# A change to a kernel

A Trainium2 kernel in Tile. Each change is traced through the code before it is run; then its result is given, and at the end why.

## The inputs

From the reference program:

~~~python
D_MODEL = 1024
BATCH = 1
SEQ = 256
DEPTH = 2
GDN_HEADS = 8
GDN_DK = 128
GDN_DV = 128
GDN_QK = GDN_HEADS * GDN_DK
GDN_WIDTH = GDN_HEADS * GDN_DV
GDN_CONV_CH = 2 * GDN_QK + GDN_WIDTH
CONV_WIDTH = 5
CHUNK = 64
DIFF_HEADS = 8
DIFF_DH = 64
DIFF_DV = 2 * DIFF_DH
DIFF_QK = DIFF_HEADS * 2 * DIFF_DH
DIFF_WIDTH = DIFF_HEADS * DIFF_DV
Q_BLOCK = 128
ROPE_THETA = 500000.0
ROPE_DIM = DIFF_DH // 4
EPS = 1e-6
_SEG = (GDN_QK, GDN_QK, GDN_WIDTH, 4 * GDN_HEADS, GDN_WIDTH,
        DIFF_QK, DIFF_QK, DIFF_WIDTH, DIFF_WIDTH, D_MODEL, D_MODEL)
N_IN = sum(_SEG)
SPLIT_IDX = tuple(sum(_SEG[:i + 1]) for i in range(len(_SEG) - 1))
kernel_name = "hybrid_gdn_diffattn_gated_merge_encoder"
_drawn_inputs = setup_inputs
def setup_inputs(seed: int = 0) -> dict:
    key = jax.random.key(seed)
    ks = jax.random.split(key, 16)
    f32 = jnp.float32
    x = jax.random.normal(ks[0], (BATCH, SEQ, D_MODEL), f32)
    positions = (jnp.arange(SEQ, dtype=jnp.int32)[None, :]
                 + jax.random.randint(ks[1], (BATCH, 1), 0, 4096, dtype=jnp.int32))
    norm_w = 1.0 + 0.02 * jax.random.normal(ks[2], (DEPTH, D_MODEL), f32)
    w_in = jax.random.normal(ks[3], (DEPTH, D_MODEL, N_IN), f32) * D_MODEL ** -0.5
    conv_w = jax.random.normal(ks[4], (DEPTH, CONV_WIDTH, GDN_CONV_CH), f32) * CONV_WIDTH ** -0.5
    a_log = jnp.log(jax.random.uniform(ks[5], (DEPTH, 2, GDN_HEADS), f32, 1.0, 16.0))
    dt = jnp.exp(jax.random.uniform(ks[6], (DEPTH, 2, GDN_HEADS), f32, math.log(1e-3), math.log(1e-1)))
    dt_bias = dt + jnp.log(-jnp.expm1(-dt))
    gdn_norm_w = 1.0 + 0.02 * jax.random.normal(ks[7], (DEPTH, GDN_DV), f32)
    diff_lambda = 0.1 * jax.random.normal(ks[8], (DEPTH, 4, DIFF_DH), f32)
    diff_subln_w = 1.0 + 0.02 * jax.random.normal(ks[9], (DEPTH, DIFF_DV), f32)
    w_pa = jax.random.normal(ks[10], (DEPTH, GDN_WIDTH, D_MODEL), f32) * GDN_WIDTH ** -0.5
    w_pb = jax.random.normal(ks[11], (DEPTH, DIFF_WIDTH, D_MODEL), f32) * DIFF_WIDTH ** -0.5
    w_out = jax.random.normal(ks[12], (DEPTH, D_MODEL, D_MODEL), f32) * D_MODEL ** -0.5
    final_norm_w = 1.0 + 0.02 * jax.random.normal(ks[13], (D_MODEL,), f32)
    return {"x": x, "positions": positions, "norm_w": norm_w, "w_in": w_in, "conv_w": conv_w,
            "a_log": a_log, "dt_bias": dt_bias, "gdn_norm_w": gdn_norm_w,
            "diff_lambda": diff_lambda, "diff_subln_w": diff_subln_w, "w_pa": w_pa,
            "w_pb": w_pb, "w_out": w_out, "final_norm_w": final_norm_w}
def setup_inputs(seed=0):
    import zlib
    import numpy as np
    out = dict(_drawn_inputs(seed))
    spreads = {}
    factors = {'norm_w': 2.785,
     'gdn_norm_w': 6.407,
     'diff_lambda': 3.625,
     'diff_subln_w': 8.0,
     'final_norm_w': 2.739}
    for name, (base, spread) in spreads.items():
        noise = np.random.default_rng([zlib.crc32(name.encode()), seed]).standard_normal(out[name].shape)
        drawn = base * np.exp(spread * noise) if base else spread * noise
        out[name] = __import__('jax').numpy.asarray(drawn.astype(out[name].dtype))
    for name, factor in factors.items():
        out[name] = (out[name] * factor).astype(out[name].dtype)
    return out
~~~

## The kernel

This version passes the check below. Parts that the changes do not touch are left out, as marked.

~~~python
import math
from contextlib import ExitStack, nullcontext
import concourse.bass as bass
import concourse.tile as tile
from concourse import mybir
from concourse._compat import with_exitstack
F32 = mybir.dt.float32
F32R = mybir.dt.float32r
I32 = mybir.dt.int32
AF = mybir.ActivationFunctionType
ALU = mybir.AluOpType
AX = mybir.AxisListType
PSUM = bass.MemoryType.PSUM
DRAM = bass.MemoryType.DRAM
P = 128
DM = 1024
KT = DM // P
SEQ = 256
NM = SEQ // P
DEPTH = 2
NH = 8
TAPS = 5
DH = 64
RD = 8
EPS = 1e-6
HP = None
WARM = 1
BIG = -1.0e30
INV_FREQ = [
# ... lines 30 to 38 left out
TWO_PI_A = 6.28125
TWO_PI_B = 1.93500518798828125e-3
TWO_PI_C = 2.0 * math.pi - TWO_PI_A - TWO_PI_B
C_QA, C_KA, C_VA, C_AB, C_ZA = 0, 1024, 2048, 3072, 3104
C_QB, C_KB, C_VB, C_ZB, C_GA, C_GB = 4128, 5152, 6176, 7200, 8224, 9248
# ... lines 44 to 62 left out
):
    nc = tc.nc
    V, S, G, T = nc.vector, nc.scalar, nc.gpsimd, nc.tensor
    def pool(name, bufs=1, space=None):
        kw = {} if space is None else {"space": space}
        return ctx.enter_context(tc.tile_pool(name=name, bufs=bufs, **kw))
    const = pool("const")
    wpool = pool("wpool")
    big = pool("big")
    work = pool("work", 2)
# ... lines 73 to 77 left out
    def bank(name):
        return ps_m.tile([P, 512], F32, tag="m", name=name)
    def banks2(name):
        return [ps_p.tile([P, 512], F32, tag="p", name=f"{name}{i}") for i in range(2)]
    def bank_c(name):
        return ps_c.tile([P, 512], F32, tag="c", name=name)
    def mid(ap, n):
        return ap.unsqueeze(1).to_broadcast([ap.shape[0], n] + list(ap.shape[1:]))
    def last(ap, n):
        return ap.unsqueeze(ap.ndim).to_broadcast(list(ap.shape) + [n])
    mark = {}
    ident = const.tile([P, P], F32, name="ident")
    tri = const.tile([P, 2, P], F32, name="tri")
# ... lines 91 to 93 left out
    id2 = const.tile([64, 32], F32, name="id2")
# ... lines 95 to 99 left out
    mhalf = const.tile([P, 16], F32, name="mhalf")
    phalf = const.tile([P, 16], F32, name="phalf")
    G.memset(mhalf, -0.5)
    G.memset(phalf, 0.5)
    pos_i = const.tile([P, NM], I32, name="pos_i")
    with nc.allow_non_contiguous_dma(reason="one position per partition"):
        G.dma_start(out=pos_i, in_=positions.rearrange("o (m p) -> p (o m)", p=P))
    def e4(name, tag):
        return [big.tile([P, NM, 512], F32, tag=tag, name=f"{name}_{i}", bufs=2) for i in range(2)]
    def heads4(ap):
        return ap.rearrange("p (h e) -> p h e", e=P)
    def rsqrt_rows(dst, src, scale, n, power=None):
        pre = small.tile([P, 16], F32, tag="rspre", name="rspre")
        G.tensor_scalar(pre[:, :n], src, scale, EPS, ALU.mult, ALU.add)
        mark["pow"] = G.tensor_tensor(dst, pre[:, :n], (power or mhalf)[:, :n], ALU.pow).ins
    def norm_row(w_row, nm):
        row = work.tile([P, DM], F32, tag="w4c", name=f"wr_{nm}", bufs=3)
        nc.scalar.dma_start(out=row[0:1, :], in_=w_row.unsqueeze(0))
        wb = [bank(f"wb_{nm}{i}") for i in range(2)]
        for i in range(2):
            T.matmul(wb[i], tri[0:1, 0, :], row[0:1, 512 * i : 512 * i + 512], start=True, stop=True)
        return wb
    def norm_weights(w_row, nm):
        wb = work.tile([P, DM], F32, tag="w4c", name=f"wb_{nm}", bufs=3)
        nc.sync.dma_start(out=wb, in_=w_row.partition_broadcast(P))
        return [wb[:, :512], wb[:, 512:]]
    def norm_tiles(nm, m):
        return (work.tile([P, DM], F32, tag="w4c", name=f"h_{nm}{m}", bufs=3),
                small.tile([P, 1], F32, tag="xr", name=f"xr_{nm}{m}"),
                small.tile([P, 2], F32, tag="xss", name=f"xss_{nm}{m}"))
    def norm_factor(xt_, m, h, r, ss, halves_):
        for i in halves_:
            sq = S.activation(h[:, 512 * i : 512 * i + 512], xt_[i][:, m, :], AF.Square,
                              accum_out=ss[:, i : i + 1]).ins
        V.tensor_tensor(r, ss[:, 0:1], ss[:, 1:2], ALU.add)
        rsqrt_rows(r, r, 1.0 / DM, 1)
        return sq
    def normed(xt_, wb, m, nm, after=None):
        h, r, ss = norm_tiles(nm, m)
        sq = norm_factor(xt_, m, h, r, ss, range(2))
        for i in range(2):
            cs = slice(512 * i, 512 * i + 512)
            with behind(after):
                hh = V.scalar_tensor_tensor(h[:, cs], xt_[i][:, m, :], r, wb[i],
                                            ALU.mult, ALU.mult).ins
        mark["norm", m] = sq, hh
        return h
    def split_T(dst, src, m, nm, bank=bank, w=None):
        pt = bank(f"pt_{nm}{m}")
        for j in range(4):
            tr = T.transpose(pt[:, j * P : (j + 1) * P], src[:, j, :], ident).ins
        mark["turn"] = tr
        ptv = pt.rearrange("p (j t) -> p j t", j=4)
        hi = dst[:, 0, :, m * P : (m + 1) * P]
        lo = dst[:, 1, :, m * P : (m + 1) * P]
        if w is None:
            a_ = S.copy(hi, ptv).ins
            mark["split"] = a_, V.tensor_tensor(lo, ptv, hi.bitcast(F32), ALU.subtract).ins
        else:
            S.activation(hi, ptv, AF.Copy, scale=w)
            V.scalar_tensor_tensor(lo, ptv, w, hi.bitcast(F32), ALU.mult, ALU.subtract)
    def pair(nm):
        return [big.tile([P, 2, 4, SEQ], F32R, tag="p8", name=f"{nm}_{i}", bufs=4) for i in range(2)]
    def behind(ins):
        return nullcontext() if ins is None else tc.issue_after(ins)
    def weights(w, c0, n, nm, homes=(None,) * 4, ahead=True, later=None, spare=()):
        for kp in range(4):
            act, dve = (later or {}).get(kp, (None, None))
            with tc.high_priority(offset=HP) if ahead and homes[kp] is None else nullcontext():
                if homes[kp] is not None:
                    hi, lo = homes[kp][:, 0], homes[kp][:, 1]
                else:
                    hi = wpool.tile([P, 2, 512], F32R, tag="hi", name=f"hi_{nm}{kp}", bufs=2)
                    lo = wpool.tile([P, 2, 512], F32R, tag="lo", name=f"lo_{nm}{kp}", bufs=2)
                if kp in spare:
                    raw = work.tile([P, 2, 512], F32, tag="w4a", name=f"raw_{nm}{kp}", bufs=2)
                else:
                    raw = wpool.tile([P, 2, 512], F32, tag="raw", name=f"raw_{nm}{kp}", bufs=3)
                nc.sync.dma_start(
                    out=raw[:, :, :n],
                    in_=w[kp * 256 : (kp + 1) * 256, c0 : c0 + n].rearrange("(k p) c -> p k c", p=P))
                with behind(act):
                    S.copy(hi[:, :, :n], raw[:, :, :n])
                with behind(dve):
                    V.tensor_tensor(lo[:, :, :n], raw[:, :, :n], hi[:, :, :n].bitcast(F32),
                                    ALU.subtract)
            for k in range(2):
                yield 2 * kp + k, hi[:, k, :n], lo[:, k, :n]
    def proj_tm(act, w, c0, n, evac, nm, places=(None,) * 4):
        accs = banks2(f"pp_{nm}")
        for kt, hi, lo in weights(w, c0, n, nm, places):
            for m in range(NM):
                ts_ = slice(m * P, (m + 1) * P)
                o = accs[m][:, :n]
                T.matmul(o, act[kt // 4][:, 0, kt % 4, ts_], hi, start=kt == 0, stop=False)
                T.matmul(o, act[kt // 4][:, 0, kt % 4, ts_], lo, start=False, stop=False)
                mark["proj"] = T.matmul(o, act[kt // 4][:, 1, kt % 4, ts_], hi, start=False,
                                        stop=kt == KT - 1).ins
        for m in range(NM):
            evac(m, accs[m][:, :n])
    def homes(tags, nm):
        for tag, n in tags:
            t_ = big.tile([P, n, 2, 2, 512], F32R, tag=tag, name=f"w{tag}_{nm}")
            for k in range(n):
                yield t_[:, k]
    def proj_by_tile(act, w, c0, evac, nm, places, later=None, turn=None, spare=(), between=None):
        accs = banks2(f"pp_{nm}")
        ws = []
        parts = weights(w, c0, 512, nm, places, ahead=False, later=later, spare=spare)
        if between is None:
            ws.extend(parts)
        for m in range(NM):
            ts_ = slice(m * P, (m + 1) * P)
            o = accs[m]
            for kt in range(KT):
                if len(ws) == kt:
                    if kt == 2:
                        between()
                    ws.append(next(parts))
                hi, lo = ws[kt][1:]
                if kt == 6 and turn and turn(m):
                    mark["proj"] = turn(m)
                ah, al = (act[kt // 4][:, part, kt % 4, ts_] for part in range(2))
                for a_, w_ in ((ah, hi), (ah, lo), (al, hi)):
                    with behind(mark.get("proj")):
                        mark["proj"] = T.matmul(o, a_, w_, start=kt == 0 and a_ is ah and w_ is hi,
                                                stop=kt == KT - 1 and a_ is al).ins
            evac(m, o)
            yield
    def proj_fm(act, w, c0, evac, nm):
        accs = [a.rearrange("p (b t) -> p b t", b=2) for a in banks2(f"pf_{nm}")]
        for kt, hi, lo in weights(w, c0, 512, nm, later=mark.pop("later", None)):
            for b in range(4):
                cs = slice(b * P, (b + 1) * P)
# ... lines 234 to 245 left out
    halves = (slice(0, 64), slice(64, P))
    def silu2(dst, ps):
        S.activation(dst, ps, AF.Tanh, scale=0.5)
        V.scalar_tensor_tensor(dst, dst, 1.0, ps, ALU.add, ALU.mult)
    def srcdst(d, mm):
        return (2 * mm, 2 * mm + 1) if d == 0 else (2 * mm + 1, 2 * mm)
    U_ = big.tile([P, 2, 16, P], F32, name="U_")
    zeros = U_[:, 0, 0:4, :].rearrange("p t i -> p (t i)")
# ... lines 254 to 263 left out
    def prenorm(m, xt_, wb_, l_, after=None):
        h = normed(xt_, wb_, m, f"n{l_}", after)
        for i in range(2):
            split_T(hT[i], heads4(h[:, 512 * i : 512 * i + 512]), m, f"h{l_}{i}", bank_c)
            mark["turn", m, i], mark["split", m, i] = mark["turn"], mark["split"]
    hT = pair("hT0")
    prenorm(0, xt, wb, 0)
    for l in range(DEPTH):
        lam0 = 0.8 - 0.6 * math.exp(-0.3 * l)
        wl = w_in[l]
        vb = e4(f"vb{l}", "ev")
        def evac_v(i):
            def evac(m, ps):
                S.copy(vb[i][:, m, :], ps)
            return evac
        places = list(homes((("A", 1), ("ktm", 1), ("vtm", 1), ("B", 1)), f"vb{l}"))
        later, between = {}, None
        if l == 0:
            def between():
                prenorm(1, xt, wb, 0, mark["split", 0, 1][1])
                for kp in range(1, 4):
                    later[kp] = None, mark["norm", 1][1]
        else:
            later = {2: mark["norm", 0], 3: mark["split", 0, 0]}
            mark["later"] = {0: mark["norm", 1], 1: mark["norm", 1]}
        for _ in proj_by_tile(hT, wl, C_VB, evac_v(0), f"vb{l}0", places,
                              later=later, spare=() if l else (1, 3), between=between,
                              turn=lambda m: None if m or not l else mark["turn", 1, 0]):
            pass
        if l == 0:
            norms = mark["pow"]
            with tc.issue_after(norms):
                G.memset(U_, 0.0)
            pos_f = const.tile([P, NM], F32, name="pos_f")
            with tc.issue_after(mark["norm", 1][1]):
                V.tensor_copy(pos_f, pos_i)
            freq = const.tile([P, RD], F32, name="freq")
            for i, f in enumerate(INV_FREQ):
                V.memset(freq[:, i : i + 1], f)
            ang = const.tile([P, NM, RD], F32, name="ang")
            for m in range(NM):
                V.tensor_scalar(ang[:, m, :], freq, pos_f[:, m : m + 1], None, ALU.mult)
            turns = const.tile([P, NM, RD], F32, name="turns")
            turns_i = const.tile([P, NM, RD], I32, name="turns_i")
            V.tensor_scalar(turns, ang, 1.0 / (2.0 * math.pi), None, ALU.mult)
            V.tensor_copy(turns_i, turns)
            V.tensor_copy(turns, turns_i)
            for c in (TWO_PI_A, TWO_PI_B, TWO_PI_C):
                V.scalar_tensor_tensor(ang, turns, -c, ang, ALU.mult, ALU.add)
            PI_IN = 3.1415925
            V.tensor_scalar(ang, ang, PI_IN, -PI_IN, ALU.min, ALU.max)
            sin = const.tile([P, NM, RD], F32, name="sin")
            cos = const.tile([P, NM, RD], F32, name="cos")
            ang2 = const.tile([P, NM, RD], F32, name="ang2")
            over = const.tile([P, NM, RD], F32, name="over")
            V.tensor_scalar(ang2, ang, math.pi / 2, None, ALU.add)
            V.tensor_scalar(over, ang2, math.pi, None, ALU.is_gt)
            V.scalar_tensor_tensor(ang2, over, -2.0 * math.pi, ang2, ALU.mult, ALU.add)
            V.tensor_scalar(ang2, ang2, PI_IN, -PI_IN, ALU.min, ALU.max)
        cw_rows = work.tile([TAPS * 24, P], F32, tag="cwr", name=f"cwr{l}", bufs=1)
# ... lines 324 to 326 left out
        cw = small.tile([P, TAPS, 24], F32, tag="cw", name=f"cw{l}")
        V.tensor_copy(cw.rearrange("p t b -> p (t b)"), cw_ps[:, : TAPS * 24])
        prm = small.tile([P, 2, 16], F32, tag="prm", name=f"prm{l}")
        with tc.issue_after(norms):
            G.dma_start(out=prm[:, 0, :],
                        in_=a_log[l].rearrange("d h -> (d h)").partition_broadcast(P))
        with tc.issue_after(norms):
            G.dma_start(out=prm[:, 1, :],
                        in_=dt_bias[l].rearrange("d h -> (d h)").partition_broadcast(P))
        nega = small.tile([P, 16], F32, tag="nega", name=f"nega{l}")
        S.activation(nega, prm[:, 0, :], AF.Exp)
        V.tensor_scalar(nega, nega, -1.0, None, ALU.mult)
        nw = small.tile([P, 2], F32, tag="nw", name=f"nw{l}")
        with nc.allow_non_contiguous_dma(reason="one weight per partition"):
            with tc.issue_after(norms):
                G.dma_start(out=nw[:, 0:1], in_=gdn_norm_w[l].unsqueeze(1))
            with tc.issue_after(norms):
                G.dma_start(out=nw[:, 1:2], in_=diff_subln_w[l].unsqueeze(1))
        lp = work.tile([P, 4, DH], F32, tag="w2c", name=f"lp{l}", bufs=3)
        with tc.issue_after(norms):
            G.dma_start(out=lp.rearrange("p a b -> p (a b)"),
                        in_=diff_lambda[l].rearrange("a b -> (a b)").partition_broadcast(P))
        lq = work.tile([P, 2, DH], F32, tag="w2c", name=f"lq{l}", bufs=3)
        for i in range(2):
            V.tensor_tensor(lq[:, i, :], lp[:, 2 * i, :], lp[:, 2 * i + 1, :], ALU.mult)
        ls = small.tile([P, 2], F32, tag="ls", name=f"ls{l}")
        V.tensor_reduce(ls, lq, AX.X, ALU.add)
        ls_ = S.activation(ls, ls, AF.Exp).ins
        if l == 0:
            for t_, a_ in ((sin, ang), (cos, ang2)):
                with tc.issue_after(ls_):
                    ls_ = S.activation(t_, a_, AF.Sin).ins
        neglam = small.tile([P, 1], F32, tag="neglam", name=f"neglam{l}")
        V.scalar_tensor_tensor(neglam, ls[:, 1:2], -lam0, ls[:, 0:1], ALU.add, ALU.subtract)
        sqj = work.tile([P, P], F32, tag="sqj", name=f"sqj{l}", bufs=1)
        qkT = [big.tile([P, 2, 4, SEQ], F32, tag="p8", name=f"qkT{l}_{i}", bufs=4) for i in range(2)]
        def qk_part(s_, i):
                def evac_qk(m, ps):
                    st = work.tile([P, 512], F32, tag="w2a", name=f"stg{l}{s_}{i}{m}", bufs=2)
                    S.copy(st, ps)
                    g_ = st.rearrange("p (g e) -> p g e", e=DH)
                    x12 = g_[:, :, 0 : 2 * RD].rearrange("p g (x r) -> p g x r", x=2)
                    both = lambda t_: mid(mid(t_[:, m, :], 2), 8)
                    r4 = small.tile([P, 2, 8, 2, RD], F32, tag="r4", name=f"r4{l}{s_}{i}{m}", bufs=1)
                    V.tensor_tensor(r4[:, 0], x12, both(cos), ALU.mult)
                    V.tensor_tensor(r4[:, 1], x12, both(sin), ALU.mult)
                    V.tensor_tensor(x12[:, :, 0], r4[:, 0, :, 0], r4[:, 1, :, 1], ALU.subtract)
                    V.tensor_tensor(x12[:, :, 1], r4[:, 0, :, 1], r4[:, 1, :, 0], ALU.add)
                    pt = bank(f"qkt{l}{m}{s_}{i}")
                    for b in range(4):
                        T.transpose(pt[:, b * P : (b + 1) * P], st[:, b * P : (b + 1) * P], ident)
                    S.mul(qkT[i][:, s_, :, m * P : (m + 1) * P],
                          pt.rearrange("p (b t) -> p b t", b=4), (DH ** -0.5, 1.0)[s_])
                proj_tm(hT, wl, (C_QB, C_KB)[s_] + 512 * i, 512, evac_qk, f"qk{l}{s_}{i}")
        def vb_part(i):
            proj_tm(hT, wl, C_VB + 512 * i, 512, evac_v(i), f"vb{l}{i}")
        ab = small.tile([P, NM, 32], F32, tag="ab", name=f"ab{l}")
        wab = wpool.tile([P, 2, 512], F32, tag="raw", name=f"wab{l}", bufs=3)
        wab = wab.rearrange("p a b -> p (a b)")[:, : KT * 32].rearrange("p (k c) -> p k c", k=KT)
        nc.sync.dma_start(out=wab, in_=wl[:, C_AB : C_AB + 32].rearrange("(k p) c -> p k c", p=P))
        wabr = wpool.tile([P, 2, 512], F32R, tag="hi", name=f"wabr{l}", bufs=2)
        wabr = wabr.rearrange("p a b -> p (a b)")[:, : KT * 64].rearrange("p (k c) -> p k c", k=KT)
        S.copy(wabr[:, :, 0:32], wab)
        V.tensor_tensor(wabr[:, :, 32:64], wab, wabr[:, :, 0:32].bitcast(F32), ALU.subtract)
        abp = ps_p.tile([P, 512], F32, tag="p", name=f"abp{l}")
        for kt in range(KT):
            for part in range(2):
                T.matmul(abp[0:64, :SEQ], wabr[:, kt, :], hT[kt // 4][:, part, kt % 4, :],
                         start=kt == 0 and part == 0, stop=kt == KT - 1 and part == 1)
        abT = work.tile([64, SEQ], F32, tag="w2c", name=f"abT{l}", bufs=3)
        S.copy(abT, abp[0:64, :SEQ])
        abq = bank_c(f"abq{l}")
        for m in range(NM):
            T.matmul(abq[:, m * 32 : (m + 1) * 32], abT[:, m * P : (m + 1) * P], id2,
                     start=True, stop=True)
        V.tensor_copy(ab.rearrange("p m c -> p (m c)"), abq[:, :64])
        a_ = small.tile([P, NM, 32], F32, tag="ga_", name=f"ga_{l}")
        V.tensor_scalar(a_[:, :, 0:16], ab[:, :, 0:16], -1.0, None, ALU.mult)
        V.tensor_tensor(a_[:, :, 16:32], ab[:, :, 16:32], mid(prm[:, 1, :], NM), ALU.add)
        e_ = small.tile([P, NM, 40], F32, tag="ge_", name=f"ge_{l}")
        ev = e_[:, :, 0:32]
        V.scalar_tensor_tensor(ev, a_, -1.0, a_, ALU.mult, ALU.min)
        S.activation(ev, ev, AF.Exp)
        V.tensor_scalar(ev, ev, 1.0, None, ALU.add)
        kq = big.tile([P, NH, NM, 2, P], F32, tag="kq", name=f"kq{l}")
        ktm = big.tile([P, NM, NH, P], F32, tag="ktm", name=f"ktm{l}")
        vtm = big.tile([P, NM, NH, P], F32, tag="vtm", name=f"vtm{l}")
        ssk = small.tile([P, NM, NH], F32, tag="ssk", name=f"ssk{l}")
        ssq = small.tile([P, NM, NH], F32, tag="ssq", name=f"ssq{l}")
        nrm = small.tile([P, NM, NH], F32, tag="nrm", name=f"nrm{l}")
        def conv(seg, c_base, slot, g):
            def evac_conv(acc, b0):
                vf = []
                for b in range(2):
                    j4 = b0 + b
                    cb = c_base // P + 4 * g + j4
                    ca = work.tile([P, SEQ], F32, tag="conv", name=f"cv{seg}{l}{g}{j4}", bufs=2)
                    S.activation(ca, acc[:, b, :], AF.Copy, scale=cw[:, 2, cb : cb + 1])
                    for j in (0, 1, 3, 4):
                        sft = j - 2
                        o0, o1 = max(0, -sft), SEQ - max(0, sft)
                        V.scalar_tensor_tensor(ca[:, o0:o1], acc[:, b, o0 + sft : o1 + sft],
                                               cw[:, j, cb : cb + 1], ca[:, o0:o1],
                                               ALU.mult, ALU.add)
                    th = work.tile([P, SEQ], F32, tag="vf", name=f"th{seg}{l}{g}{j4}", bufs=2)
                    S.activation(th, ca, AF.Tanh, scale=0.5)
                    if slot is None:
                        f_ = th.rearrange("p (m t) -> p m t", m=NM)
                    else:
                        f_ = kq[:, 4 * g + j4, :, slot, :]
                    mark["conv"] = V.scalar_tensor_tensor(
                        f_, th.rearrange("p (m t) -> p m t", m=NM), 1.0,
                        ca.rearrange("p (m t) -> p m t", m=NM), ALU.add, ALU.mult).ins
                    vf.append(f_)
                pt = bank_c(f"ct{seg}{l}{g}{b0}")
# ... lines 442 to 450 left out
                if seg == "k":
                    S.copy(ktm[:, :, bs, :].rearrange("p m b d -> p b m d"), ptv)
                ss = ssk if seg == "k" else ssq
                for b in range(2):
                    for m in range(NM):
# ... lines 456 to 459 left out
        gdr = dram.tile([NM, 8, 2, P], F32, tag="gdr", name=f"gdr{l}")
        lnc = small.tile([P, 2, NM, NH], F32, tag="lnc", name=f"lnc{l}")
        nE = small.tile([P, 4, NH], F32, tag="nE", name=f"nE{l}")
        E_ = small.tile([P, 4, NH], F32, tag="E_", name=f"E_{l}")
        def log_decays():
            kss = e_[:, :, 32:40]
            V.tensor_scalar(kss, ssk, 4.0 * EPS, None, ALU.add)
            kh = small.tile([P, NM, NH], F32, tag="kh", name=f"kh{l}")
            V.tensor_scalar(kh, kss, 1.0 / 16.0, None, ALU.mult)
            G.tensor_tensor(nrm.rearrange("p m h -> p (m h)"), kh.rearrange("p m h -> p (m h)"),
                            phalf, ALU.pow)
            S.activation(e_, e_, AF.Ln)
            V.scalar_tensor_tensor(ev, a_, 0.0, ev, ALU.max, ALU.add)
            for d in range(2):
                V.scalar_tensor_tensor(lnc[:, d], ev[:, :, d * 8 : d * 8 + 8], -1.0, kss,
                                       ALU.mult, ALU.subtract)
            glog = small.tile([P, NM, 16], F32, tag="glog", name=f"glog{l}")
            V.tensor_tensor(glog, ev[:, :, 16:32], mid(nega, NM), ALU.mult)
# ... lines 478 to 483 left out
            grow = work.tile([8, 4, P], F32, tag="w2c", name=f"grow{l}", bufs=3)
# ... lines 485 to 491 left out
            ngc = small.tile([P, 4, NH], F32, tag="ngc", name=f"ngc{l}")
# ... lines 493 to 495 left out
            V.tensor_tensor(lnc.rearrange("p d c h -> p (d c) h"), lnc.rearrange("p d c h -> p (d c) h"),
                            ngc, ALU.add)
        A = big.tile([P, 2, NM, 4, P], F32, tag="A", name=f"A{l}")
        B = big.tile([P, NM, NH, 2, P], F32, tag="B", name=f"B{l}")
        kds = small.tile([P, 2, NH], F32, tag="kds", name=f"kds{l}")
        def gram(nm, g, c, slot):
            gp = bank_c(f"{nm}{l}{g}{c}")
            for j4 in range(4):
                kqh = kq[:, 4 * g + j4, c]
                T.matmul(gp[:, j4 * P : (j4 + 1) * P], kqh[:, 0, :], kqh[:, slot, :],
                         start=True, stop=True)
            return heads4(gp)
        def decays(g, c):
# ... lines 509 to 512 left out
            end = (P - 1) * (1 - c)
            G.tensor_tensor(kds[:, c, hs4], dec[:, c, :, end], lnc[:, c, c, hs4], ALU.add)
            for d in range(2):
                sg = 1 - 2 * d
# ... lines 517 to 522 left out
        def weigh_k(g, c):
            dec = B[:, c, 4 * g : 4 * g + 4].rearrange("p h d i -> p d h i")
            dsum = work.tile([P, 4, P], F32, tag="w2c", name=f"dsum{l}{g}{c}", bufs=3)
            V.tensor_tensor(dsum, dec[:, 0], dec[:, 1], ALU.add)
            V.tensor_tensor(A[:, g, c], gram("kk", g, c, 0), dsum, ALU.mult)
        def weigh_q(g, c):
            bv = B[:, c, 4 * g : 4 * g + 4]
            V.tensor_tensor(bv, gram("kq", g, c, 1).unsqueeze(2).to_broadcast([P, 4, 2, P]), bv, ALU.mult)
        osb = lambda g, c: kq[:, 4 * g : 4 * g + 4, c, 1, :]
        adr = dram.tile([4, 16, 32, 32], F32, tag="adr", name=f"adr{l}")
        udr = dram.tile([2, 4, 2, 16, 32, 32], F32, tag="udr", name=f"udr{l}")
        la, lt, X = (work.tile([P, 32, 32], F32, tag="w4c", name=f"{nm}{l}", bufs=3) for nm in ("la", "lt", "X"))
        tmp = work.tile([P, 256], F32, tag="fstmp", name=f"fstmp{l}", bufs=1)
        def turn_blocks():
            S.activation(kds, kds, AF.Exp)
            Av = A.rearrange("p g c h i -> p (g c h) i")
            for b in range(4):
                G.dma_start(out=adr[b].rearrange("t j i -> j t i"), in_=Av[blk(b), :, blk(b)])
            adv = adr.rearrange("b t j i -> (b t) j i")
            G.dma_start(out=la[0:64], in_=adv)
            G.dma_start(out=lt[64:P], in_=adv)
            G.memset(X, 0.0)
            G.memset(X.rearrange("p c i -> p (c i)")[:, 0:1024:33], 1.0)
        def take_blocks():
            with tc.issue_after(mark["conv"]):
                V.tensor_copy(la[64:P], lt[64:P].rearrange("p j i -> p i j"))
        def substitute(j0, j1):
            for j in range(j0, j1):
                ni, nr = 31 - j, j + 1
                tv = tmp[:, : nr * ni].rearrange("p (c i) -> p c i", c=nr)
                V.tensor_tensor(tv, mid(la[:, j, j + 1 :], nr), last(X[:, :nr, j], ni), ALU.mult)
                V.tensor_tensor(X[:, :nr, j + 1 :], X[:, :nr, j + 1 :], tv, ALU.subtract)
        def spread_blocks():
            V.tensor_copy(lt, X.rearrange("p c i -> p i c"))
            for d in range(2):
                ps_ = slice(64 * d, 64 * d + 64)
                for w, src_ in enumerate((X, lt) if d == 0 else (lt, X)):
                    G.dma_start(out=udr[w, :, :, 8 * d : 8 * d + 8].rearrange("b g t j i -> (b g) (t j i)"),
                                in_=src_[ps_].rearrange("p j i -> p (j i)"))
        tix = lambda d, c, j4: (2 * d + c) * 4 + j4
        flat = lambda ap: ap.rearrange("p b e -> p (b e)")
        every = [(c, j4) for c in range(NM) for j4 in range(4)]
        def in_step(*gens):
            gens = list(gens)
            while gens:
                gens = [g_ for g_ in gens if next(g_, True) is None]
        def merges(g):
            U = U_[:, g]
            T64 = work.tile([P, 16, 64], F32, tag="w4c", name=f"T64{l}{g}", bufs=3)
# ... lines 572 to 584 left out
            y64 = work.tile([P, NM, 4, 32], F32, tag="w2c", name=f"y64{l}{g}", bufs=3)
# ... lines 586 to 622 left out
            y128 = work.tile([P, NM, 4, 64], F32, tag="w2c", name=f"y128{l}{g}", bufs=3)
            for c, j4 in every:
                for d in range(2):
                    ha, hb = halves[d], halves[1 - d]
                    T.matmul(y128p[hb, c, j4, :], A[ha, g, c, j4, hb], T64[ha, tix(d, c, j4), :],
                             start=True, stop=True)
            S.copy(y128, y128p)
            yield
            zt128 = v4(bank_c(f"zt128{l}{g}"))
# ... lines 632 to 640 left out
        def chunks(g):
            U = U_[:, g]
            h0 = 4 * g
            hs4 = slice(h0, h0 + 4)
            def four(nm, lhs, rhs):
                ps = bank_c(f"{nm}{l}{g}")
                for j4 in range(4):
                    T.matmul(ps[:, j4 * P : (j4 + 1) * P], lhs(j4), rhs(j4), start=True, stop=True)
                return ps
            y1 = [A[:, g, d] for d in range(2)]
            st = [ktm[:, d, hs4, :] for d in range(2)]
            y2 = [vtm[:, 1 - d, hs4, :] for d in range(2)]
            for d in range(2):
                ps = four(f"y1p{d}", lambda j: U[:, tix(d, d, j), :], lambda j: vtm[:, d, h0 + j, :])
                S.copy(flat(y1[d]), ps)
            yield
            for d in range(2):
                G.tensor_tensor(st[d], st[d], last(kds[:, d, hs4], P), ALU.mult)
                ps = four(f"sp{d}", lambda j: st[d][:, j, :], lambda j: y1[d][:, j, :])
                S.copy(flat(st[d]), ps)
            yield
            for d in range(2):
                cs = 1 - d
                ps = four(f"ks{d}", lambda j: kq[:, h0 + j, cs, 0, :], lambda j: st[d][:, j, :])
                for j4 in range(4):
                    V.scalar_tensor_tensor(y2[d][:, j4, :], ps[:, j4 * P : (j4 + 1) * P],
                                           nE[:, 2 * d + cs, h0 + j4 : h0 + j4 + 1],
                                           y2[d][:, j4, :], ALU.mult, ALU.add)
            yield
            for d in range(2):
                cs = 1 - d
                ps = four(f"y2p{d}", lambda j: U[:, tix(d, cs, j), :], lambda j: y2[d][:, j, :])
                S.copy(flat(y2[d]), ps)
                ps = four(f"qs{d}", lambda j: kq[:, h0 + j, cs, 1, :], lambda j: st[d][:, j, :])
                for j4 in range(4):
                    S.activation(osb(g, cs)[:, j4, :], ps[:, j4 * P : (j4 + 1) * P], AF.Copy,
                                 scale=E_[:, 2 * d + cs, h0 + j4 : h0 + j4 + 1])
            yield
            for c in range(NM):
                po = bank_c(f"po{l}{g}{c}")
                for j4 in range(4):
                    for d in range(2):
                        yy = y1[d] if d == c else y2[d]
                        T.matmul(po[:, j4 * P : (j4 + 1) * P], B[:, c, h0 + j4, d, :], yy[:, j4, :],
                                 start=d == 0, stop=d == 1)
                V.tensor_tensor(osb(g, c), heads4(po), osb(g, c), ALU.add)
            yield
        s_all = small.tile([P, NH, 2, NM], F32, tag="s_all", name=f"s_all{l}")
        ssb = small.tile([P, NM, NH], F32, tag="ssb", name=f"ssb{l}")
        ob = e4(f"ob{l}", "eo")
        def head(h):
            es = work.tile([P, 2, NM, SEQ], F32, tag="w4a", name=f"es{l}{h}", bufs=2)
            mx = small.tile([P, 2, NM], F32, tag="mx", name=f"mx{l}{h}")
            sp = banks2(f"sc{l}{h}")
            for qt in range(NM):
                for n in (1, 0):
                    rows = slice(64 * n, 64 * n + 64)
                    with nullcontext() if n else tc.high_priority(offset=HP):
                        mm = T.matmul(sp[n][:, qt * SEQ : (qt + 1) * SEQ],
                                      qkT[h // 4][rows, 0, h % 4, qt * P : (qt + 1) * P],
                                      qkT[h // 4][rows, 1, h % 4, :], start=True, stop=True)
                    if qt or not n:
                        tc.keep_in_program_order(mm)
            for n in range(2):
                spv = sp[n].rearrange("p (q k) -> p q k", q=NM)
                V.tensor_reduce(mx[:, n, :], spv, AX.X, ALU.max, negate=True)
                for qt in range(NM):
                    S.activation(es[:, n, qt, :], spv[:, qt, :], AF.Exp, bias=mx[:, n, qt : qt + 1],
                                 accum_out=s_all[:, h, n, qt : qt + 1])
            cc = small.tile([P, NM], F32, tag="cc", name=f"cc{l}{h}")
            V.reciprocal(cc, s_all[:, h, 1, :])
            V.scalar_tensor_tensor(cc, s_all[:, h, 0, :], neglam, cc, ALU.mult, ALU.mult)
            ap_ = bank(f"at{l}{h}")
            aT = work.tile([P, NM, SEQ], F32, tag="w2a", name=f"aT{l}{h}", bufs=2)
            for qt in range(NM):
                V.scalar_tensor_tensor(es[:, 0, qt, :], es[:, 1, qt, :], cc[:, qt : qt + 1],
                                       es[:, 0, qt, :], ALU.mult, ALU.add)
                for kt in range(NM):
                    T.transpose(ap_[:, kt * SEQ + qt * P : kt * SEQ + (qt + 1) * P],
                                es[:, 0, qt, kt * P : (kt + 1) * P], ident)
            S.copy(aT.rearrange("p k q -> p (k q)"), ap_)
            op_ = bank(f"av{l}{h}")
            for qt in range(NM):
                for kt in range(NM):
                    T.matmul(op_[:, qt * P : (qt + 1) * P], aT[:, kt, qt * P : (qt + 1) * P],
                             vb[h // 4][:, kt, h % 4 * P : h % 4 * P + P], start=kt == 0, stop=kt == NM - 1)
            oh = ob[h // 4][:, :, h % 4 * P : h % 4 * P + P]
            S.copy(oh, op_[:, :SEQ].rearrange("p (q e) -> p q e", q=NM))
            for qt in range(NM):
                S.activation(sqj[:, :P], oh[:, qt, :], AF.Square, accum_out=ssb[:, qt, h : h + 1])
        zb = e4(f"zb{l}", "ex")
        za = [work.tile([P, NM, 512], F32, tag="w4c", name=f"za{l}_{i}", bufs=3) for i in range(2)]
        def z_part(z, c_base, nm, i):
            def evac_z(m, ps):
                silu2(z[i][:, m, :], ps)
            proj_tm(hT, wl, c_base + 512 * i, 512, evac_z, f"{nm}{l}{i}")
        conv("k", C_KA, 0, 0)
# ... lines 738 to 748 left out
        decays(1, 1)
        weigh_k(1, 1)
        turn_blocks()
        weigh_q(0, 0)
        weigh_q(0, 1)
        conv("q", C_QA, 1, 1)
        take_blocks()
        qk_part(0, 1)
        weigh_q(1, 0)
        weigh_q(1, 1)
        substitute(0, 31)
        spread_blocks()
        conv("v", C_VA, None, 0)
        qk_part(1, 0)
        conv("v", C_VA, None, 1)
        qk_part(1, 1)
        head(0)
        z_part(zb, C_ZB, "zb", 0)
        head(1)
        z_part(zb, C_ZB, "zb", 1)
        head(2)
        head(3)
        z_part(za, C_ZA, "za", 0)
        in_step(merges(0), merges(1))
        head(4)
        head(5)
        in_step(chunks(0), chunks(1))
        z_part(za, C_ZA, "za", 1)
        head(6)
        head(7)
        r0 = small.tile([P, NM, NH], F32, tag="r0", name=f"r0{l}")
        V.reciprocal(r0, s_all[:, :, 0, :].rearrange("p h q -> p q h"))
        rb = small.tile([P, NM, NH], F32, tag="rb", name=f"rb{l}")
        V.tensor_tensor(ssb, ssb, r0, ALU.mult)
        V.tensor_tensor(ssb, ssb, r0, ALU.mult)
        rsqrt_rows(rb.rearrange("p q h -> p (q h)"), ssb.rearrange("p q h -> p (q h)"), 1.0 / P, 16)
        V.scalar_tensor_tensor(rb, rb, 0.5 * (1.0 - lam0), r0, ALU.mult, ALU.mult)
        def gated(o_, z_, r_, nw_, yT, nm):
            for i in range(2):
                for m in range(NM):
                    zv, ov = heads4(z_[i][:, m, :]), o_(i, m)
                    for j in range(4):
                        V.scalar_tensor_tensor(ov[:, j, :], ov[:, j, :],
                                               r_[:, m, 4 * i + j : 4 * i + j + 1],
                                               zv[:, j, :], ALU.mult, ALU.mult)
                    split_T(yT[i], ov, m, f"{nm}{i}", w=nw_)
        ybT = pair(f"ybT{l}")
        gated(lambda i, m: heads4(ob[i][:, m, :]), zb, rb, nw[:, 1:2], ybT, f"yb{l}")
        def gate(c_base, nm, tag):
            gt = e4(nm, tag)
            for i in range(2):
                def evac_g(m, ps, i=i):
                    S.activation(gt[i][:, m, :], ps, AF.Tanh, scale=0.5)
                proj_tm(hT, wl, c_base + 512 * i, 512, evac_g, f"{nm}{i}")
            return gt
        def branch(yT, w_, gt, nm):
            for i in range(2):
                def evac_p(m, ps, i=i):
                    gs = gt[i][:, m, :]
                    V.scalar_tensor_tensor(gs, gs, 1.0, ps, ALU.add, ALU.mult)
                proj_tm(yT, w_, 512 * i, 512, evac_p, f"{nm}{i}")
        gtb = gate(C_GB, f"gb{l}", "ev")
        branch(ybT, w_pb[l], gtb, f"pb{l}")
        gta = gate(C_GA, f"ga{l}", "eo")
        rq2 = small.tile([P, NM, NH], F32, tag="rq2", name=f"rq2{l}")
        rq = small.tile([P, NM, NH], F32, tag="rq", name=f"rq{l}")
        V.tensor_scalar(rq2, ssq, 0.25 * P, EPS * P, ALU.mult, ALU.add)
        G.tensor_tensor(rq.rearrange("p c h -> p (c h)"), rq2.rearrange("p c h -> p (c h)"),
                        mhalf, ALU.pow)
        V.tensor_tensor(rq2, rq, rq, ALU.mult)
        sso = small.tile([P, NM, NH], F32, tag="sso", name=f"sso{l}")
        for m in range(NM):
            for h in range(NH):
                S.activation(sqj[:, :P], osb(h // 4, m)[:, h % 4, :], AF.Square,
                             accum_out=sso[:, m, h : h + 1])
        V.tensor_tensor(sso, sso, rq2, ALU.mult)
        ro = small.tile([P, NM, NH], F32, tag="ro", name=f"ro{l}")
        rsqrt_rows(ro.rearrange("p c h -> p (c h)"), sso.rearrange("p c h -> p (c h)"), 1.0 / P, 16)
        V.scalar_tensor_tensor(ro, ro, 0.5, rq, ALU.mult, ALU.mult)
        yaT = pair(f"yaT{l}")
        gated(osb, za, ro, nw[:, 0:1], yaT, f"ya{l}")
        branch(yaT, w_pa[l], gta, f"pa{l}")
        mT = pair(f"mT{l}")
        for i in range(2):
            for m in range(NM):
                V.tensor_tensor(gta[i][:, m, :], gta[i][:, m, :], gtb[i][:, m, :], ALU.add)
                split_T(mT[i], heads4(gta[i][:, m, :]), m, f"mg{l}{i}")
        xt = e4(f"xt{l + 1}", "ex")
        for i in range(2):
            nc.sync.dma_start(out=xt[i], in_=xdr[:, i])
        def evac_o(i):
            def evac(m, ps):
                xs = xt[i][:, m, :]
                V.scalar_tensor_tensor(xs, ps, 0.5, xs, ALU.mult, ALU.add)
            return evac
        proj_tm(mT, w_out[l], 0, 512, evac_o(0), f"o{l}0",
                [None, None] + list(homes((("ktm", 1), ("vtm", 1)), f"o{l}0")))
        more = l + 1 < DEPTH
        wb = norm_weights(norm_w[l + 1] if more else final_norm_w, f"n{l + 1}")
        o_last = proj_by_tile(mT, w_out[l], 512, evac_o(1), f"o{l}1",
                              list(homes((("kq", 2), ("B", 2)), f"o{l}1")),
                              turn=lambda m: mark["turn", 0, 0] if m and more else None)
        outs = []
        for m in range(NM if not more else 0):
            outs.append(norm_tiles("nf", m))
            h, r, ss = outs[m]
            S.activation(h[:, 512:], xt[0][:, m, :], AF.Square, accum_out=ss[:, 0:1])
            V.tensor_tensor(h[:, :512], xt[0][:, m, :], wb[0], ALU.mult)
        if more:
            hT = pair(f"hT{l + 1}")
            xdr = dram.tile([P, 2, NM, 512], F32, tag="xdr", name=f"xdr{l}")
        for m, _ in enumerate(o_last):
            if more:
                prenorm(m, xt, wb, l + 1)
            else:
                h, r, ss = outs[m]
                hv = h.rearrange("p (i d) -> p i d", i=2)
                norm_factor(xt, m, h, r, ss, (1,))
                S.activation(hv[:, 0], hv[:, 0], AF.Copy, scale=r)
                V.scalar_tensor_tensor(hv[:, 1], xt[1][:, m, :], r, wb[1], ALU.mult, ALU.mult)
                for i in range(2):
                    nc.sync.dma_start(out=out[0, m * P : (m + 1) * P, 512 * i : 512 * i + 512],
                                      in_=hv[:, i])
        if more:
            for i in range(2):
                with behind(mark["pow"] if i else None):
                    G.dma_start(out=xdr[:, i], in_=xt[i])
_INS = ["x", "positions", "norm_w", "w_in", "conv_w", "a_log", "dt_bias", "gdn_norm_w",
        "diff_lambda", "diff_subln_w", "w_pa", "w_pb", "w_out", "final_norm_w"]
def kernel(**inputs):
# ... lines 879 to 883 left out
    for name in _INS:
        a = _np.ascontiguousarray(inputs[name])
        arrays[f"in_{name}_dram"] = a
        args.append(nc.dram_tensor(f"in_{name}_dram", a.shape, mybir.dt.from_np(a.dtype),
                                   kind="ExternalInput").ap())
    args.append(nc.dram_tensor("out_0_dram", (1, SEQ, DM), F32, kind="ExternalOutput").ap())
    with tile.TileContext(nc, schedule_with_timeline_sim=True) as tc:
        hybrid_encoder(tc, *args)
    r = _run(nc, [arrays], core_ids=[0])
    return r.results[0]["out_0_dram"]
~~~

## The check

Each version is built for the chip and then run in the instruction-level simulator with its race detector on. The run must end, and the outputs must be finite and agree with the reference within bounds. A version can fail by a data race, a semaphore race, a deadlock, NaN or inf, wrong values, a read of memory that it has not written, or a refusal by the build. The simulator fills memory that was never written with NaN and refuses most reads of bytes that still belong to an earlier tile. Tile gives a tile its slot at its first write; tiles of one tag take their slots in the order in which the code first writes them, while other ready work may be reordered; a deadlock over slots is found when the kernel is built.

## Change 1, to the kernel above

~~~diff
--- before.py
+++ after.py
@@ -284,10 +284,11 @@
                 for kp in range(1, 4):
                     later[kp] = None, mark["norm", 1][1]
         else:
-            later = {2: mark["norm", 0], 3: mark["split", 0, 0]}
+            later = {0: (None, mark["evac_o", 1, 0]), 1: (mark["norm", 0][0], mark["norm", 0][1]),
+                     2: mark["norm", 0], 3: mark["split", 0, 0]}
             mark["later"] = {0: mark["norm", 1], 1: mark["norm", 1]}
         for _ in proj_by_tile(hT, wl, C_VB, evac_v(0), f"vb{l}0", places,
-                              later=later, spare=() if l else (1, 3), between=between,
+                              later=later, spare=(1, 3), between=between,
                               turn=lambda m: None if m or not l else mark["turn", 1, 0]):
             pass
         if l == 0:
@@ -386,8 +387,11 @@
         nc.sync.dma_start(out=wab, in_=wl[:, C_AB : C_AB + 32].rearrange("(k p) c -> p k c", p=P))
         wabr = wpool.tile([P, 2, 512], F32R, tag="hi", name=f"wabr{l}", bufs=2)
         wabr = wabr.rearrange("p a b -> p (a b)")[:, : KT * 64].rearrange("p (k c) -> p k c", k=KT)
-        S.copy(wabr[:, :, 0:32], wab)
-        V.tensor_tensor(wabr[:, :, 32:64], wab, wabr[:, :, 0:32].bitcast(F32), ALU.subtract)
+        late = mark["norm", 1] if l else (None, None)
+        with behind(late[0]):
+            S.copy(wabr[:, :, 0:32], wab)
+        with behind(late[1]):
+            V.tensor_tensor(wabr[:, :, 32:64], wab, wabr[:, :, 0:32].bitcast(F32), ALU.subtract)
         abp = ps_p.tile([P, 512], F32, tag="p", name=f"abp{l}")
         for kt in range(KT):
             for part in range(2):
@@ -767,14 +771,14 @@
         head(1)
         z_part(zb, C_ZB, "zb", 1)
         head(2)
+        z_part(za, C_ZA, "za", 0)
         head(3)
-        z_part(za, C_ZA, "za", 0)
+        head(4)
+        z_part(za, C_ZA, "za", 1)
         in_step(merges(0), merges(1))
-        head(4)
         head(5)
+        head(6)
         in_step(chunks(0), chunks(1))
-        z_part(za, C_ZA, "za", 1)
-        head(6)
         head(7)
         r0 = small.tile([P, NM, NH], F32, tag="r0", name=f"r0{l}")
         V.reciprocal(r0, s_all[:, :, 0, :].rearrange("p h q -> p q h"))
@@ -825,7 +829,8 @@
         ro = small.tile([P, NM, NH], F32, tag="ro", name=f"ro{l}")
         rsqrt_rows(ro.rearrange("p c h -> p (c h)"), sso.rearrange("p c h -> p (c h)"), 1.0 / P, 16)
         V.scalar_tensor_tensor(ro, ro, 0.5, rq, ALU.mult, ALU.mult)
-        yaT = pair(f"yaT{l}")
+        yaT = big.tile([P, 2, 2, 4, SEQ], F32R, tag="B", name=f"yaT{l}")
+        yaT = [yaT[:, i] for i in range(2)]
         gated(osb, za, ro, nw[:, 0:1], yaT, f"ya{l}")
         branch(yaT, w_pa[l], gta, f"pa{l}")
         mT = pair(f"mT{l}")
@@ -839,14 +844,14 @@
         def evac_o(i):
             def evac(m, ps):
                 xs = xt[i][:, m, :]
-                V.scalar_tensor_tensor(xs, ps, 0.5, xs, ALU.mult, ALU.add)
+                mark["evac_o", i, m] = V.scalar_tensor_tensor(xs, ps, 0.5, xs, ALU.mult, ALU.add).ins
             return evac
         proj_tm(mT, w_out[l], 0, 512, evac_o(0), f"o{l}0",
                 [None, None] + list(homes((("ktm", 1), ("vtm", 1)), f"o{l}0")))
         more = l + 1 < DEPTH
         wb = norm_weights(norm_w[l + 1] if more else final_norm_w, f"n{l + 1}")
         o_last = proj_by_tile(mT, w_out[l], 512, evac_o(1), f"o{l}1",
-                              list(homes((("kq", 2), ("B", 2)), f"o{l}1")),
+                              list(homes((("kq", 2), ("B", 2)), f"o{l}1")), spare=(1, 3),
                               turn=lambda m: mark["turn", 0, 0] if m and more else None)
         outs = []
         for m in range(NM if not more else 0):
~~~

### Trace

**Step 1, the hunks.**
- a. `later` for layer 1 gains keys 0 and 1. `spare` becomes `(1, 3)` in both layers, so raws 1 and 3 take tag `w4a` (2 slots) instead of `raw` (3 slots).
- b. The two `wabr` writes (tag `hi`) are placed behind `mark["norm", 1]` when `l` is 1.
- c. `z_part(za, C_ZA, "za", 0)` moves before `head(3)`, and part 1 moves before `in_step(merges(0), merges(1))`. Heads 4 to 6 shift. Tags touched include `w4c`, `w4a`, `p`, `m`, `c`.
- d. `yaT` moves from tag `p8` to one tile of tag `B`.
- e. `evac_o` records `mark["evac_o", i, m]`.
- f. `o_last` gets `spare=(1, 3)`.

**Step 2, hunks a and e: are the marks defined, and do their edges point backward?**
`mark["evac_o", 1, 0]` is set when `o_last` of layer 0 runs `evac(m, o)` at m=0, before layer 1 builds `later`. It is a Vector instruction and is used in the dve place. `mark["norm", 0]` is `(sq, hh)`, from ScalarE and VectorE, set by `prenorm(0, ...)` in the same loop. In layer 1 all four copies and subtractions therefore follow instructions written earlier. None of these targets needs a layer 1 weight. At `l == 0` the `else` is not taken. This closes.

**Step 3, hunks a and f: does `w4a` hold up?**
A raw is [128, 2, 512] fp32, 4096 bytes per partition. `es` is [128, 2, 2, 256] fp32, also 4096 bytes, so the slots do not grow. In first-write order the tag has es 0 to 7, then raw o1 (kp 1, 3), then raw vb (kp 1, 3) of layer 1, then es again. Each raw is released by its own hi copy and lo subtraction. `es` 7 is last read by the transposes in `head(7)`, long before `o_last`. The whole `[:, :, :n]` is loaded with n=512, so no unwritten byte is read.

**Step 4, hunk b: can `wabr` behind `norm 1` close a loop through tag `hi`?**
The vb projection of layer 1 uses four homes and no `hi` slot. The earlier `hi` tiles belong to `o{l}0`, kp 0 and 1, which release without layer 1. `prenorm(1)` at the end of layer 0 needs `xt` and `o_last`, whose weights sit in `kq` and `B` homes. No edge returns to `wabr`. At `l == 0`, `late` is `(None, None)`. This closes.

**Step 5, hunk d: size and lifetime of `yaT` in `B`.**
`B` is 2·8·2·128·4 = 16384 bytes per partition; `yaT` is 2·2·4·256·4 = 16384. `yaT[:, i]` is [128, 2, 4, 256], the shape `split_T` indexes. `B` is last read by the `po` matmuls in `chunks`, and `gated(osb, za, ...)` needs their sums anyway. The next `B` tile is the home for `o{l}1`, also 16384 bytes, waiting on the last matmul of `branch(yaT, ...)`. `mT` depends on that branch already, so the wait goes forward. `p8` only loses tiles. This closes.

**Step 6, hunk c: how many `w4c` slots does the new order need?**
The tag has `bufs=3`. Its users around here are `la, lt, X`, then `za{l}_0`, `za{l}_1`, and one `T64{l}{g}` per merge generator.

Former order of first writes: za_0, T64_0, T64_1, then za_1 after the merges. Three tiles are live during the merges, exactly the slots, and za_1 takes a T64 slot afterwards.

New order: za_0 (before `head(3)`), za_1 (before the merges), T64_0, T64_1. The first three take every slot once `la`, `lt` and `X` are released by `spread_blocks` and the earlier copy. T64_1 is the fourth tile.

**Step 7, who can free a slot for T64_1?**
`za` is read only by `gated(osb, za, ...)`. That reads `osb`, finished by `chunks(0)` and `chunks(1)`. `chunks(1)` reads `U_[:, 1]`, which `merges(1)` completes, and `merges(1)` needs T64_1: its `y128p` matmuls read `T64[ha, tix(d, c, j4), :]`. So neither `za` slot can come free before T64_1 exists: the products that read za_0 take only `osb(0, m)`, but they also take `ro`, which is computed from `sso` over all heads. Only T64_0 can serve, after its last reader, which is no earlier than the y128 matmuls of `merges(0)`.

**Step 8, can `merges(0)` run ahead to its y128 stage?**
`in_step` takes one step of each generator in turn, so the first merge stages of g=1 are written before the y128 stage of g=0. Tag `w2c` is first written in the order y64_0, y64_1, y128_0, y128_1, as the y64 and y128 lines and `in_step` suggest. The order binds y128_0 and any `c` bank of its stage behind y64_1 and the earlier `c` banks of g=1.

The question is whether those earlier g=1 tiles need T64_1. The first write of T64 and the y64 matmuls are in left-out lines (572 to 584, 586 to 622). The printed pattern is `A[ha, ..., hb]` times `T64[ha, ...]` at the 64 level. `spread_blocks` stores X and its transpose separately in `udr`, which suits one copy into `U_` and one into T64. If T64 is thus filled at the start and y64 reads it, the circle is: T64_1 waits for T64_0; T64_0 waits for y128 of g=0; that waits by tag order for y64_1; y64_1 waits for T64_1. The left-out lines prevent full proof.

**Step 9, the alternative.**
If T64 were first written only by a late evacuation, y128p of g=0 might take a free `c` bank and release T64_0 in time. That depends on the unseen number of `c` banks and on order there. The printed count, four tiles for three slots with two of them held past the merges, stands either way.

**Step 10, remaining part of c.**
The `hT` reads of `z_part` and the `es` order of heads 4 to 7 stay consistent. `head` does not depend on the merges. Nothing further turns up.

**Step 11, weighing.**
Hunks a, b, d, e and f close. The moved `z_part(za, C_ZA, "za", 1)` leaves T64_1 without a slot unless T64_0 is released while `merges(1)` is held back, which the lockstep order of shared tags most likely forbids. The forecast is a deadlock over slots found while building, in layer 0 already; the residual doubt is in the left-out merge lines.

Verdict before the run: it deadlocks (chance of passing: 14 in 100).

### Result

The version deadlocked.

~~~text
DeadlockException: Deadlock detected!
Tile T6401_2602 (needed by I-2603, InstMemset from kernel.py::576) is waiting for a slot of tag 'w4c' of pool 'work' (bufs=3); all of that tag's slots are held by T6400_2595, za0_0_361, za0_1_362.
Tile raw_vb101_4152 (needed by I-4153, InstDMACopy from kernel.py::178) is waiting for a slot of tag 'w4a' of pool 'work' (bufs=2); all of that tag's slots are held by raw_o011_4026, raw_o013_4034.
Tile wkq_o01_4015 (needed by I-4028, InstTensorCopy from kernel.py::182) is waiting for a slot of tag 'kq' of pool 'big' (bufs=1); all of that tag's slots are held by kq0_336.
Tile hi_pa002_3787 (needed by I-3791, InstTensorCopy from kernel.py::182) is waiting for a slot of tag 'hi' of pool 'wpool' (bufs=2); all of that tag's slots are held by hi_pa000_3751, hi_pa001_3769.
Tile raw_pa011_3847 (needed by I-3848, InstDMACopy from kernel.py::178) is waiting for a slot of tag 'raw' of pool 'wpool' (bufs=3); all of that tag's slots are held by raw_pa002_3789, raw_pa003_3807, raw_pa010_3829.
If the tiles on a line above must be live at the same time, raise bufs= for their tag or give some of them another tag.
  line 895, in kernel: with tile.TileContext(nc, schedule_with_timeline_sim=True) as tc:
~~~

## Trying a fix

Steps 6 to 8 found it: `T6401` is the fourth `w4c` tile for bufs=3, behind `T6400`, `za0_0` and `za0_1`. A repair must supply a slot for `T64_1` before `merges(1)`; first writing `za_1` after both merges does so without more space. The message's other lines follow from this block.

~~~diff
--- before.py
+++ after.py
@@ -775,6 +775,6 @@
         head(3)
         head(4)
+        in_step(merges(0), merges(1))
         z_part(za, C_ZA, "za", 1)
-        in_step(merges(0), merges(1))
         head(5)
         head(6)
~~~

`za_0`, `T64_0` and `T64_1` now fill the three `w4c` slots, and `za_1` takes a slot that a finished `T64` frees. The other new placements stay, and no tile grows. The waits on `w4a`, `kq`, `hi` and `raw` should clear once chunks and `gated` can run. The main risk is a second fault in the new `spare` raws, the `B` home or the edges behind the norms, which the first deadlock may have hidden. Chance of passing: 84 in 100.

The patched version passed the check.

The run confirms that moving za part 1 behind the merges clears the deadlock, and the lines on `w4a`, `kq`, `hi` and `raw` clear with it. The patch cures the fault and gives up only that part's place ahead of `in_step(merges(0), merges(1))`. Every other hunk stays; they passed together, none was tested alone, and the patched version was not run on a chip.

## Why change 1 failed

The rule comes from the check's text and the message: a tag has `bufs` slots, and its tiles are first written in code order. A tile that waits for a slot can be served only by a held tile whose last use does not depend on it. The kernel before the change was protected because za part 1 stood after `in_step(chunks(0), chunks(1))`, behind both merges.

On a chip. The build stops while the instructions are being ordered, so no program exists and nothing reaches a chip.

The trace in hindsight. Steps 6 and 7 decided it; their count of four tiles for three slots matches the message.

Step 1a is false for layer 0 in saying that the raws take `w4a` instead of `raw`: `spare` was `(1, 3)` there before the change, so the move is new in layer 1 only.

Step 3 is false in "the tag has es 0 to 7, then raw o1": in layer 0 raws 1 and 3 of the vb projection come first, since `spare` held `(1, 3)` there already. Its conclusion stands.

Step 2 is false in "all four copies and subtractions": key 0 is `(None, mark["evac_o", 1, 0])`, so the copy of kp 0 is placed behind nothing. It is also false in "None of these targets needs a layer 1 weight": the norm's Vector instruction reads `wb`, which is loaded from `norm_w[1]`. No target needs a `w_in` weight of layer 1, so its conclusion stands.

Step 6 is false in saying that `spread_blocks` and the earlier copy release all three of `la`, `lt` and `X`: `la` is last read by the products in `substitute`. Its count is not affected.

Step 7 is false in "`za` is read only by `gated(osb, za, ...)`": `silu2` also reads `dst` in its own evacuation. The last reader is still `gated`.

Step 8 rested on left-out lines for T64's filling and the circle. The message shows that `T6400` was still held when the order stopped; through which tiles its release waits for `T6401` is not printed and stays inferred. Step 9's late evacuation is ruled out: the first write that waits is a memset, I-2603, numbered close after T6400_2595.

The patched version keeps the `w4a`, `wabr` and `yaT` hunks and passes, which agrees with steps 3 to 5, though no run tested them alone.

To carry over. When a change alters the order of first writes in a tag, or how long its tiles are held, go through the tag's tiles in first-write order against `bufs`. More tiles than slots is no fault in itself; it deadlocks when no held tile can reach its last use without the tile that waits.
